# A change to a kernel

A Trainium2 kernel in raw Bass. Each change is traced through the code before it is run; then its result is given, and at the end why.

## The inputs

From the reference program:

~~~python
D_MODEL = 1024
BATCH = 1
SEQ = 256
DEPTH = 1
RET_HEADS = 8
RET_DK = 64
RET_DV = 128
DN_HEADS = 8
DN_DK = 128
DN_DV = 128
CHUNK = 128
SHORT_CONV = 4
FFN_CONV = 3
D_FF = 2816
ROPE_BASE = 10000.0
EPS = 1e-6
GN_EPS = 1e-5
RET_QK = RET_HEADS * RET_DK
RET_V = RET_HEADS * RET_DV
DN_QK = DN_HEADS * DN_DK
DN_V = DN_HEADS * DN_DV
SPLITS = (RET_QK, RET_QK, RET_V, RET_V, DN_QK, DN_QK, DN_V, DN_V, DN_HEADS, DN_HEADS, D_MODEL, D_MODEL)
D_IN = sum(SPLITS)
DN_CONV_CH = 2 * DN_QK + DN_V
DEPTH_2 = 2
N_META = 16
N_MIXERS = 2
EXPAND = 2
D_INNER = EXPAND * D_MODEL
RMS_EPS = 1e-6
N_RWKV_LAYERS = (DEPTH_2 + 1) // 2
N_MLA_LAYERS = DEPTH_2 // 2
RWKV_HEAD = 64
RWKV_HEADS = D_INNER // RWKV_HEAD
DECAY_LORA = 64
AAA_LORA = 64
RWKV_WIDTHS = (D_INNER, D_INNER, D_INNER, D_INNER, DECAY_LORA, AAA_LORA)
N_LERP = len(RWKV_WIDTHS)
RWKV_IN = sum(RWKV_WIDTHS)
GN_EPS_2 = 64e-5
MLA_HEADS = 16
QK_NOPE = 128
QK_ROPE = 64
V_HEAD = 128
Q_LORA = 512
KV_LORA = 256
Q_BLOCK = 128
def setup_inputs(seed=0):
    out = dict(first_inputs(seed))
    for name, value in second_inputs(seed + 1).items():
        if name != "x":
            out[name + "_2"] = value
    return out
def setup_inputs(seed=0):
    import zlib
    import numpy as np
    out = dict(_drawn_inputs(seed))
    spreads = {}
    factors = {'ffn_conv_b': 3.617,
     'rwkv_k_k_2': 3.21,
     'rwkv_ln_w_2': 2.977,
     'mla_q_norm_2': 5.043,
     'mla_kv_norm_2': 3.786,
     'rwkv_ln_b_2': 3.705}
    for name, (base, spread) in spreads.items():
        noise = np.random.default_rng([zlib.crc32(name.encode()), seed]).standard_normal(out[name].shape)
        drawn = base * np.exp(spread * noise) if base else spread * noise
        out[name] = __import__('jax').numpy.asarray(drawn.astype(out[name].dtype))
    for name, factor in factors.items():
        out[name] = (out[name] * factor).astype(out[name].dtype)
    return out
~~~

## The kernel

This version passes the check below. Parts that the changes do not touch are left out, as marked.

~~~python
from contextlib import ExitStack
import numpy as np
import concourse.bass as bass
from concourse import mybir
F32 = mybir.dt.float32
F32R = mybir.dt.float32r
ALU = mybir.AluOpType
ACT = mybir.ActivationFunctionType
AX_X = mybir.AxisListType.X
P = 128
D = 1024
DT = D // P
T1 = 256
# ... lines 14 to 16 left out
CH = 128
# ... lines 18 to 22 left out
RCH = [(0, META), (META, CH), (META + CH, CH)]
INNER = 2048
IT = INNER // P
AH = 16
LEVELS = 7
EPS = 1e-6
GN_EPS = 1e-5
# ... lines 30 to 43 stand in the diff
RW_G, RW_WLO = 3 * INNER, 4 * INNER
MLA_CKV, MLA_ROPE, MLA_G = 512, 768, 832
def weight_order():
    def tile(w, k, m, off=0):
# ... lines 48 to 89 left out
FILL = {"start": 1, "bonus": 1, "grams": 4, "gram0": 4, "first": 4}
for _l in range(1, LEVELS):
    FILL.update({f"y{_l}": 2, f"delta{_l}": 2 if _l <= 4 else 1})
# ... lines 93 to 98 left out
    names = list(FILL)
    n = RW_AHEAD + sum(RW_OUTS) * p + sum(FILL[x] for x in names[:names.index(slot) + 1])
    return min(n, sum(RW_OUTS) * PAIRS)
# ... lines 102 to 107 stand in the diff
    DN_FILL.update({f"y{_l}": 0 if _l == 4 else 2, f"delta{_l}": 1 if _l == 6 else 2})
DN_FILL.update({"wv": 1, "s": 1, "v1": 1})
assert sum(DN_FILL.values()) == DN_BLOCKS, sum(DN_FILL.values())
def dn_fill_end(g, slot):
    names = list(DN_FILL)
    return DN_BLOCKS * g + sum(DN_FILL[x] for x in names[:names.index(slot) + 1])
RET_FILL = {}
# ... lines 115 to 124 stand in the diff
    return sum(RET_FILL[x] for x in names[:names.index(slot) + 1])
NBLOCKS = len(weight_order())
NCHUNKS = -(-NBLOCKS // CB)
VECTORS = [("g_mix", 8), ("ret_norm_g", 8), ("dn_conv_w", 96), ("dn_norm_g", 1), ("g_ffn", 8),
# ... lines 129 to 131 left out
           ("mla_kv_norm_2", 2), ("a_log", 1), ("dt_bias", 1)]
VOFF, _at = {}, 0
for _name, _n in VECTORS:
    VOFF[_name] = _at
    _at += _n
# ... lines 137 to 199 left out
def build(nc, xT, metaT, wstream, vecs, consts, decays, wdbda, wlora, outT):
    ctx = ExitStack()
    with ctx:
# ... lines 203 to 205 left out
        def S(name):
            if name not in sems:
                sems[name] = ctx.enter_context(nc.semaphore(name))
            return sems[name]
# ... lines 210 to 216 left out
        sd = sb("sd", [P, T2])
# ... lines 218 to 220 left out
        def part(name, shape, dtype=F32R):
# ... lines 222 to 242 left out
        def area(at, *dims):
            n = int(np.prod(dims))
            assert at + n <= ARENA, (at, n)
            v = arena[:, at:at + n]
            if len(dims) == 2:
                v = v.rearrange("p (a b) -> p a b", a=dims[0])
            elif len(dims) == 3:
                v = v.rearrange("p (a b c) -> p a b c", a=dims[0], b=dims[1])
            elif len(dims) == 4:
                v = v.rearrange("p (a b c d) -> p a b c d", a=dims[0], b=dims[1], c=dims[2])
            taken[0] = at + n
            return v
        raw = area(0, 24, T1 + 3)
        dz, gr, gd = area(0, 8, T1), area(2048, 8, T1), area(4096, 8, T1)
        conv = area(6216, 24, T1)
        qkraw = area(taken[0], 8, T1)
        ro = qkraw
# ... lines 260 to 262 left out
        rgate = area(taken[0], 8, T1)
        assert taken[0] == AT_SCORES
        sT = area(taken[0], 2, 384)
        rn2 = area(taken[0], 512)
        sq2 = area(taken[0], 512)
        wdb = area(taken[0] + 8 * T1, 8, 16)
# ... lines 269 to 275 stand in the diff
        ATd = area(taken[0], 4, P)
        attn = area(taken[0], 4, P)
        Td = area(taken[0], 2, P)
# ... lines 279 to 283 left out
        rn2b = area(26712, 512)
# ... lines 285 to 359 left out
        bank = [ctx.enter_context(nc.psum_tensor(f"bank{i}", [P, 512], F32)) for i in range(8)]
        def C(name, n=P, rows_=P):
            return con[0:rows_, COFF[name]:COFF[name] + n]
        def V(name, t, rows_=P):
            return vec[0:rows_, VOFF[name] + t:VOFF[name] + t + 1]
        def eps_col(i):
            return con[:, COFF["eps"] + i:COFF["eps"] + i + 1]
# ... lines 367 to 390 left out
        first_units = len(unit_start)
# ... lines 392 to 415 left out
        def split_lo(engine, ops, i, signal):
            whole, hi, lo, c = unit(i)
            engine.wait_ge(loaded[c % SLOTS], 16 * (c // SLOTS + 1))
            engine.wait_ge(S("w_hi_ready"), i + 1)
            ops.tensor_tensor(lo, whole, hi.bitcast(F32), ALU.subtract).then_inc(S(signal), 1)
        @block.sync
        def _(sp):
            sp.dma_start(h[:, :, META:], xT).then_inc(S("x_loaded"), 16)
            first = COFF["mean128"]
            sp.dma_start(con[:, 0:first], consts[:, 0:first]).then_inc(S("con_first"), 16)
            sp.dma_start(vec[:, :], vecs).then_inc(S("vec_loaded"), 16)
            for c in range(NCHUNKS):
                before = (c - SLOTS) * CB
                if before in unit_at:
                    sp.wait_ge(S("w_lo_even"), unit_at[before] // 2 + 1)
                    sp.wait_ge(S("w_lo_odd"), unit_at[before] // 2 + 1)
                elif c >= SLOTS:
# ... lines 433 to 440 stand in the diff
            for half in range(2):
                sp.wait_ge(S("h_tile"), 32 + 4 * (half + 1))
                sp.dma_start(outT[:, 4 * half:4 * half + 4, :], h[:, 4 * half:4 * half + 4, META:]).then_inc(S("out_stored"), 16)
            sp.wait_ge(S("out_stored"), 32)
        @block.tensor
        def _(pe):
# ... lines 447 to 449 left out
            def weights(width=1):
                b = blk[0]
                c = b // CB
                if c > seen[0]:
                    seen[0] = c
                    pe.wait_ge(loaded[c % SLOTS], 16 * (c // SLOTS + 1))
# ... lines 456 to 458 left out
            def free_bank():
                if pn[0] >= 2:
                    pe.wait_ge(S("proj_taken"), pn[0] - 1)
# ... lines 462 to 464 left out
            def project(rhs, kt, T, signal=None, base=0):
# ... lines 466 to 470 left out
                ins.then_inc(S("proj_done"), 1)
            def project_split(x_hi, x_lo, kt, signal=None, base=0, T=T1):
# ... lines 473 to 487 left out
                ins.then_inc(S("proj_done"), 1)
            def project_tokens(lhs, kt, spans):
                b0 = blk[0]
                for t, (a, n) in enumerate(spans):
# ... lines 492 to 495 left out
                    ins.then_inc(S("proj_done"), 1)
# ... lines 497 to 531 left out
            ins.then_inc(S("dbda_done"), 1)
# ... lines 533 to 545 left out
            def ret_fill(slot):
                while ret_filled[0] < ret_fill_end(slot):
# ... lines 548 to 551 left out
                    if k == DT - 1:
                        ins.then_inc(S("proj_done"), 1)
                    ret_filled[0] += 1
            ret_scores(0)
            for hd in range(H1):
# ... lines 557 to 563 left out
                nc.tensor.matmul(o[:, 0:256], vtok[:, 0, hd * P:(hd + 1) * P], sT[:, hd % 2, 0:256], start=True, stop=False)
                nc.tensor.matmul(o[:, 128:256], vtok[:, 1, hd * P:(hd + 1) * P], sT[:, hd % 2, 256:384], start=False, stop=True)\
                    .then_inc(S("ret_out"), 1)
# ... lines 567 to 579 stand in the diff
                ins = nc.tensor.matmul(bank[3][:, 8 * j:8 * j + 8], rows[0:8, r, c * CH:(c + 1) * CH], C("ident", 8, 8),
                                       start=True, stop=True)
            ins.then_inc(S("cols_done"), 1)
            ret_fill("cols")
            pe.wait_ge(S("cols_taken"), 1)
            for n in range(8):
                pe.wait_ge(S("l2_sq"), n + 1)
                nc.tensor.matmul(bank[3][:, :], C("ones"), sq2, start=True, stop=True).then_inc(S("l2_sum"), 1)
# ... lines 588 to 590 left out
            def dn_fill(upto):
                while dn_filled[0] < upto:
# ... lines 593 to 599 left out
                    if k == DT - 1:
                        ins.then_inc(S("proj_done"), 1)
# ... lines 602 to 612 left out
            def dn_tiles(g):
                return [(2 * i + c, 2 * g + i, slice(c * CH, (c + 1) * CH)) for i in range(2) for c in range(2)]
            def dn_grams(g):
                for m, hd, t in dn_tiles(g):
                    nc.tensor.matmul(bank[5][:, m * P:(m + 1) * P], conv[:, hd, t], conv[:, 8 + hd, t], start=True, stop=True)
                for m, hd, t in dn_tiles(g):
                    nc.tensor.transpose(bank[6][:, m * P:(m + 1) * P], conv[:, 16 + hd, t], C("ident"))
                for m, hd, t in dn_tiles(g):
                    ins = nc.tensor.transpose(bank[7][:, m * P:(m + 1) * P], conv[:, hd, t], C("ident"))
                ins.then_inc(S("dn_grams"), 1)
            pe.wait_ge(S("l2_done"), 8)
            pe.wait_ge(S("cols_taken"), 1)
            dn_begin(0)
# ... lines 626 to 632 stand in the diff
                dn_fill(dn_fill_end(g, "first"))
                for l in range(1, LEVELS):
                    pe.wait_ge(S("dn_step"), 7 * g + l)
# ... lines 636 to 638 left out
                    for i in range(2):
                        ins = nc.tensor.transpose(bank[3][:, i * P:(i + 1) * P], U[:, 0, 2 * i:2 * i + 2, :].rearrange("p a b -> p (a b)"),
                                                  C("ident"))
# ... lines 642 to 689 left out
                nc.tensor.matmul(bank[6][:, :], C("mean128"), sq2, start=True, stop=True).then_inc(S("dn_var"), 1)
# ... lines 691 to 712 left out
            ins.then_inc(S("proj_done"), 1)
            filled = [0]
            current = [None]
            def fill(upto):
                while filled[0] < upto:
# ... lines 718 to 740 left out
                    if k == RW_OUTS[j] - 1:
                        ins.then_inc(S("proj_done"), 1)
# ... lines 743 to 745 left out
            def fill_out(n):
                for t, k, ends in out_blocks[outs_filled[0]:outs_filled[0] + n]:
                    if t < 2 and k == 0:
                        pe.wait_ge(S("proj_taken"), pn[0] - 1 + t)
# ... lines 750 to 752 left out
                    if ends:
                        ins.then_inc(S("proj_done"), 1)
# ... lines 755 to 819 left out
            def center(p):
                pe.wait_ge(S("rw_ys"), p + 1)
                nc.tensor.matmul(bank[5][:, 0:T2], C("center64"), ys, start=True, stop=True).then_inc(S("rw_centered"), 1)
            def variance(p):
                pe.wait_ge(S("rw_sq"), p + 1)
                nc.tensor.matmul(bank[6][:, 0:T2], C("mean64"), sqr, start=True, stop=True).then_inc(S("rw_var"), 1)
            pe.wait_ge(S("proj_taken"), pn[0])
# ... lines 827 to 911 left out
            pe.wait_ge(S("proj_taken"), pn[0] + 1)
# ... lines 913 to 929 left out
            nc.tensor.matmul(bank[3][:, 0:T2], C("perm"), kr[:, 0, :], start=True, stop=True).then_inc(S("kr_swapped"), 1)
# ... lines 931 to 936 left out
            def project_q(hd):
                if hd % 2 == 0:
                    project_split(cqn_hi, cqn_lo, 4, T=T2)
                    raw = pn[0]
                project_split(cqn_hi, cqn_lo, 4, T=T2)
                if hd % 2 == 0:
                    pe.wait_ge(S("proj_taken"), raw)
# ... lines 944 to 948 left out
            def scores(hd):
# ... lines 950 to 952 left out
                pe.wait_ge(S("proj_taken"), in_ready[hd])
# ... lines 954 to 1003 left out
        def _(act):
            taken_n = [0]
            parts_done = [0]
            chain = [0]
            def link(ins):
                chain[0] += 1
                ins.then_inc(S("act_chain"), 1)
                act.wait_ge(S("act_chain"), chain[0])
            def take(out, func=ACT.Copy, rows_=slice(0, P), n=T1, **kw):
                i = taken_n[0]
                taken_n[0] += 1
                act.wait_ge(S("proj_done"), i + 1 + parts_done[0])
                nc.scalar.activation(out, bank[i % 2][rows_, 0:n], func, **kw).then_inc(S("proj_taken"), 1)
            norm_n = [0]
            def norm_square(src, slot, T):
                nc.scalar.activation(sq[:, slot, 0:T], src, ACT.Square).then_inc(S("norm_sq"), 1)
# ... lines 1020 to 1031 left out
            def split_hi(upto):
                while split[0] < min(upto, len(unit_start)):
                    i = split[0]
                    split[0] += 1
                    whole, hi, _, c = unit(i)
                    act.wait_ge(loaded[c % SLOTS], 16 * (c // SLOTS + 1))
                    if i >= HALVES:
                        act.wait_ge(*unit_used(i - HALVES))
                    nc.scalar.activation(hi, whole, ACT.Copy).then_inc(S("w_hi_ready"), 1)
# ... lines 1041 to 1050 left out
            def take_and_square(out, slot, b=None):
# ... lines 1052 to 1055 left out
                act.wait_ge(S("proj_done"), i + 1 + parts_done[0])
                norm_square(b[:, 0:T2], slot, T2)
                nc.scalar.activation(out, b[:, 0:T2], ACT.Copy).then_inc(S("proj_taken"), 1)
# ... lines 1059 to 1062 left out
            split_hi(1)
            for t in range(DT):
                act.wait_ge(S("u_tile"), t + 1)
                nc.scalar.activation(in_hi[:, t, :], u[:, t, 0:T1], ACT.Copy).then_inc(S("u_hi_ready"), 1)
            split_hi(HALVES)
            act.wait_ge(S("vec_loaded"), 16)
            act.wait_ge(S("con_loaded"), 16)
# ... lines 1070 to 1098 stand in the diff
                    b = ret_took[0]
                    take((dz, gr)[b // 8][:, b % 8, :])
                    ret_took[0] += 1
            for hd in range(H1):
# ... lines 1103 to 1123 stand in the diff
                    ret_take("cols")
# ... lines 1125 to 1132 stand in the diff
                        .then_inc(S("l2_sq"), 1)
                else:
                    act.wait_ge(S("proj_taken"), taken_n[0])
                    nc.scalar.activation(dz, dz, ACT.Silu).then_inc(S("dz_ready"), 1)
                ret_take(f"l{n}")
            dn_took = [0]
            def dn_take(upto):
                while (dn_took[0] + 1) * DT <= upto:
                    b = dn_took[0]
                    take((gd, u)[b // 8][:, b % 8, 0:T1])
                    dn_took[0] += 1
            def dn_root(g):
                act.wait_ge(S("dn_var"), g + 1)
                nc.scalar.activation(rn2, bank[6][:, :], ACT.Sqrt, bias=eps_col(0)).then_inc(S("dn_sd"), 1)
            def dn_tokens(g):
                act.wait_ge(S("dn_grams"), g + 1)
                for i in range(2):
                    hd = 2 * g + i
                    for c in range(2):
                        m = 2 * i + c
                        nc.scalar.activation(vb[:, m, :], bank[6][:, m * P:(m + 1) * P], ACT.Copy, scale=cols[:, 8 * c + hd:8 * c + hd + 1])
                    nc.scalar.activation(kdec[:, i, :], bank[7][:, 2 * i * P:(2 * i + 1) * P], ACT.Copy, scale=cols[:, 32 + hd:33 + hd])
                    ins = nc.scalar.activation(kbg[:, i, :], bank[7][:, (2 * i + 1) * P:(2 * i + 2) * P], ACT.Copy,
                                               scale=cols[:, 40 + hd:41 + hd])
# ... lines 1157 to 1160 left out
            act.wait_ge(S("cols_taken"), 1)
            for g in range(4):
                act.wait_ge(S("dn_diff"), g + 1)
# ... lines 1164 to 1170 stand in the diff
                act.wait_ge(S("dn_turned"), g + 1)
                link(nc.scalar.activation(A2d, bank[2][:, :].rearrange("p (a b) -> p a b", a=4), ACT.Copy))
                dn_pack(g, 1)
                dn_take(dn_fill_end(g, "first"))
# ... lines 1175 to 1198 left out
                nc.scalar.activation(sq2, bank[5][:, :], ACT.Square).then_inc(S("dn_o_sq"), 1)
            dn_root(3)
            nc.scalar.activation(gr, gr, ACT.Sigmoid)
            nc.scalar.activation(gd, gd, ACT.Sigmoid).then_inc(S("gates_ready"), 1)
# ... lines 1203 to 1210 left out
            def up_silu(m):
                act.wait_ge(S("upc_ready"), m + 1)
                nc.scalar.activation(prod[:, m, :], upc[:, 2 * (m % 2), :], ACT.Silu).then_inc(S("up_silu"), 1)
# ... lines 1214 to 1227 left out
            act.wait_ge(S("proj_done"), taken_n[0] + 1 + parts_done[0])
# ... lines 1229 to 1232 left out
            nc.scalar.activation(lo[64:128, 1, :], bank[i % 2][64:128, 0:T2], ACT.Copy).then_inc(S("proj_taken"), 1)
            took = [0]
            def take_rwkv(q, j):
# ... lines 1236 to 1240 left out
                if j == R_K:
                    take(gin[:, q % 2, 2, :], n=T2)
                    act.wait_ge(S("proj_taken"), taken_n[0])
                    nc.scalar.activation(kk2, gin[:, q % 2, 2, :], ACT.Square, scale=V("rwkv_k_k_2", q)).then_inc(S("rw_kk2"), 1)
# ... lines 1245 to 1257 left out
                else:
                    i = taken_n[0]
                    taken_n[0] += 1
                    act.wait_ge(S("proj_done"), i + 1 + parts_done[0])
# ... lines 1262 to 1264 left out
                    nc.scalar.activation(gtanh, bank[i % 2][:, 0:T2], ACT.Tanh, scale=0.5).then_inc(S("proj_taken"), 1)
# ... lines 1266 to 1269 left out
            def exponentials(q):
# ... lines 1271 to 1274 left out
                nc.scalar.activation(Wp, dd, ACT.Exp, scale=-DECAY_C).then_inc(S("rw_w"), 1)
# ... lines 1276 to 1290 left out
            def square(p):
# ... lines 1292 to 1294 left out
                nc.scalar.activation(sqr, bank[5][:, 0:T2], ACT.Square).then_inc(S("rw_sq"), 1)
            def deviation(p):
# ... lines 1297 to 1299 left out
                nc.scalar.activation(sdn, bank[6][:, 0:T2], ACT.Sqrt, bias=eps_col(2)).then_inc(S("rw_sd"), 1)
# ... lines 1301 to 1413 left out
            def take_k_gate(hd):
# ... lines 1415 to 1421 left out
                act.wait_ge(S("proj_done"), i + 1 + parts_done[0])
# ... lines 1423 to 1425 left out
                nc.scalar.activation(atanh, bank[i % 2][:, 0:T2], ACT.Tanh, scale=0.5).then_inc(S("proj_taken"), 1)
# ... lines 1427 to 1451 left out
        def _(dve):
            chain = [0]
            V_ = nc.vector
            def link(ins):
                chain[0] += 1
                ins.then_inc(S("dve_chain"), 1)
                dve.wait_ge(S("dve_chain"), chain[0])
# ... lines 1459 to 1469 left out
            V_.memset(raw[:, :, 0:3], 0.0).then_inc(S("raw_zeroed"), 1)
# ... lines 1471 to 1474 left out
            def split_even(upto):
                while 2 * evens[0] < min(upto, len(unit_start)):
                    split_lo(dve, V_, 2 * evens[0], "w_lo_even")
                    evens[0] += 1
            split_even(1)
            for t in range(DT):
                dve.wait_ge(S("u_tile"), t + 1)
                dve.wait_ge(S("u_hi_ready"), t + 1)
                V_.tensor_tensor(in_lo[:, t, :], u[:, t, 0:T1], in_hi[:, t, :].bitcast(F32), ALU.subtract).then_inc(S("u_lo_ready"), 1)
            dve.wait_ge(S("con_loaded"), 16)
            split_even(8 + 2)
            dve.wait_ge(S("swapped"), 1)
            cosb, sinb = C("cos", T1), C("sin", T1)
            link(V_.tensor_tensor(qk, qkraw, over(cosb, 8), ALU.mult))
            for g in range(4):
                ins = V_.tensor_tensor(qkraw[:, 2 * g:2 * g + 2, :], bank[3 + g][:, :].rearrange("p (a b) -> p a b", a=2),
# ... lines 1491 to 1548 stand in the diff
                    n = 4 * s + g
                    dve.wait_ge(S("l2_sd"), n + 1)
                    rn = (rn2, rn2b)[n % 2]
                    link(V_.reciprocal(rn, rn))
                    cc = conv[:, 8 * s + 2 * g:8 * s + 2 * g + 2, :]
                    V_.scalar_tensor_tensor(out=cc, in0=cc, scalar=sc, in1=rn.rearrange("p (a b) -> p a b", a=2),
                                            op0=ALU.mult, op1=ALU.mult).then_inc(S("l2_done"), 1)
            dve.wait_ge(S("cols_taken"), 1)
            idd = over(C("ident"), 4)
            def dn_inverse(g, quarter):
# ... lines 1559 to 1561 left out
                V_.reciprocal(rn2[:, t], rn2[:, t]).then_inc(S("dn_inv"), 1)
            def dn_scale(g, i):
                dve.wait_ge(S("dn_inv"), 4 * g + 4)
                V_.scalar_tensor_tensor(out=conv[:, 16 + 2 * g + i, :], in0=bank[5][:, i * T1:(i + 1) * T1], scalar=V("dn_norm_g", 0),
                                        in1=rn2[:, i * T1:(i + 1) * T1], op0=ALU.mult, op1=ALU.mult).then_inc(S("dn_out"), 1)
            def dn_gate(g):
# ... lines 1568 to 1570 left out
                z = conv[:, 16 + 2 * g:18 + 2 * g, :]
                V_.tensor_tensor(z, z, dz[:, 2 * g:2 * g + 2, :], ALU.mult).then_inc(S("dn_gated"), 1)
            for g in range(4):
                dve.wait_ge(S("dn_bcast"), g + 1)
                if g >= 1:
                    dve.wait_ge(S("dn_e_ready"), g)
                for i in range(2):
                    hd = 2 * g + i
                    for c in range(2):
# ... lines 1580 to 1586 stand in the diff
                V_.tensor_tensor(ATd, bank[4][:, :].rearrange("p (a b) -> p a b", a=4), Ea, ALU.mult).then_inc(S("dn_A"), 1)
                dve.wait_ge(S("dn_A"), g + 1)
                link(V_.tensor_tensor(Ea, ATd, over(C("pair"), 4), ALU.mult))
                V_.tensor_tensor(first_halves(Upd[1]), by_bit1(Ea), by_bit1(over(C("ident"), 4)), ALU.add).then_inc(S("dn_step"), 1)
                for l in range(1, LEVELS):
# ... lines 1592 to 1596 left out
                    elif g >= 1 and l == 3:
                        dn_scale(g - 1, 0)
                    elif g >= 1 and l == 4:
                        dn_gate(g - 1)
                    elif l == 5:
# ... lines 1602 to 1608 stand in the diff
                    if l == LEVELS - 1:
                        ins = V_.tensor_tensor(Ud[:, :, 64:], odd, delta, ALU.subtract)
                    else:
                        ins = V_.tensor_tensor(after(Upd[(l + 1) % 2], l, 1), halves(odd, l), halves(delta, l), ALU.subtract)
# ... lines 1613 to 1615 left out
                    elif g >= 1 and l == 3:
                        dn_scale(g - 1, 1)
                    elif l == 4:
                        link(V_.tensor_tensor(Em, Em, over(C("causal"), 4), ALU.mult))
# ... lines 1620 to 1626 left out
            dve.wait_ge(S("proj_taken"), 68 + 16)
            link(V_.tensor_tensor(gd, gd, sq[:, :, 0:T1], ALU.mult))
            V_.tensor_tensor(gr, gr, gd, ALU.add).then_inc(S("merged"), 1)
            def add_to_h(outs, first, base):
                for b in range(DT):
                    if base:
                        split_even(down_units(b))
                    dve.wait_ge(S("proj_taken"), first + b + 1)
                    V_.tensor_tensor(h[:, b, META:], h[:, b, META:], outs[:, b, :], ALU.add).then_inc(S("h_tile"), 1)
# ... lines 1636 to 1640 left out
            for t in range(DT):
                dve.wait_ge(S("u_tile"), DT + t + 1)
                dve.wait_ge(S("u_hi_ready"), DT + t + 1)
                V_.tensor_tensor(u_lo[:, t, :], u[:, t, 0:T1], u_hi[:, t, :].bitcast(F32), ALU.subtract).then_inc(S("u_lo_ready"), 1)
            V_.memset(up[:, :, 0:2], 0.0).then_inc(S("up_zeroed"), 1)
            for m in range(FT + 1):
                if m < FT:
                    s = 2 * (m % 2)
                    split_even(first_units + 2 * m + 3)
                    dve.wait_ge(S("proj_taken"), 92 + 2 * m + 2)
# ... lines 1651 to 1653 left out
                    for tap in (2, 0, 1):
                        for j in range(2):
                            w = V("ffn_conv_w", tap * 44 + j * FT + m)
                            src, dst = up[:, s + j, tap:tap + T1], upc[:, s + j, :]
# ... lines 1658 to 1677 left out
            V_.tensor_tensor(dx[:, :, 1:], u[:, :, 0:T2 - 1], u[:, :, 1:], ALU.subtract).then_inc(S("dx_ready"), 1)
# ... lines 1679 to 1707 left out
            def feats_sums(q):
                sg = gin[:, q % 2, 0, :]
                dve.wait_ge(S("proj_taken"), p0 + 8 * q + R_A + 1)
# ... lines 1711 to 1716 left out
            def feats_decay(q):
                sg = gin[:, q % 2, 0, :]
                V_.tensor_tensor(fcol[:, q % 3], cs[:, META - 1:META + CH:CH], mids, ALU.add)
                V_.tensor_tensor(dd, cs, sg, ALU.subtract).then_inc(S("rw_cs"), 1)
            def feats_gain(q):
                link(V_.tensor_scalar(kp, gin[:, q % 2, 1, :], 1.0, V("rwkv_k_a_2", q), ALU.subtract, ALU.mult))
            def feats_key(q):
                dve.wait_ge(S("proj_taken"), p0 + 8 * q + R_K + 1)
# ... lines 1725 to 1730 left out
            def feats_bonus(q):
                dve.wait_ge(S("proj_taken"), p0 + 8 * q + R_R + 1)
                V_.scalar_tensor_tensor(out=tk, in0=gin[:, q % 2, 3, :], scalar=V("rwkv_r_k_2", q), in1=kp, op0=ALU.mult, op1=ALU.mult)
            def feats_norm(q, half):
                t = slice(half * T2 // 2, (half + 1) * T2 // 2)
                if half == 0:
                    dve.wait_ge(S("proj_taken"), p0 + 8 * q + R_KK + 1)
# ... lines 1738 to 1755 left out
            for p in range(PAIRS):
# ... lines 1757 to 1780 left out
                dve.wait_ge(S("proj_taken"), p0 + 8 * p + R_BONUS + 1)
                V_.tensor_tensor(bonv[:, p % 3, :], bonv[:, p % 3, :], gin[:, p % 2, 4, :], ALU.mult).then_inc(S("rw_bonus_taken"), 1)
                for l in range(1, LEVELS):
# ... lines 1784 to 1789 left out
                    if l == 1:
                        dve.wait_ge(S("proj_taken"), p0 + 8 * p + R_G + 1)
                        V_.scalar_tensor_tensor(out=gate[:, p % 3, :], in0=gtanh, scalar=1.0, in1=gate[:, p % 3, :],
                                                op0=ALU.add, op1=ALU.mult).then_inc(S("rw_gated"), 1)
# ... lines 1794 to 1837 left out
            def post(layer):
# ... lines 1839 to 1842 left out
                for t in range(DT):
                    if t == 0:
                        dve.wait_ge(S("proj_taken"), (n1, n_all)[layer])
                    link(V_.scalar_tensor_tensor(out=mixed[:, t, :], in0=mixed[:, t, :], scalar=V("norm_post_2", 8 * layer + t),
                                                 in1=rs[:, :], op0=ALU.mult, op1=ALU.mult))
                    V_.tensor_tensor(h[:, t, :], h[:, t, :], mixed[:, t, :], ALU.add).then_inc(S("h_tile"), 1)
# ... lines 1849 to 1860 left out
            V_.tensor_tensor(kr[:, 1, :], kr[:, 1, :], kr[:, 0, :], ALU.add).then_inc(S("kr_ready"), 1)
# ... lines 1862 to 1865 left out
            for full, hi, lo_, tiles in ((ckvn, ckvn_hi, ckvn_lo, 2), (u, u2_hi, u2_lo, DT), (cqn, cqn_hi, cqn_lo, 4)):
                if full is cqn:
                    dve.wait_ge(S("cq_ready"), 4)
                for t in range(tiles):
                    n += 1
                    dve.wait_ge(S("mla_hi"), n)
                    V_.tensor_tensor(lo_[:, t, :], full[:, t, :], hi[:, t, :].bitcast(F32), ALU.subtract).then_inc(S("mla_lo"), 1)
            split_even(ffn_end + HALVES)
            def rotate_q(hd):
# ... lines 1875 to 1878 left out
                V_.tensor_tensor(q[:, 2, :], q[:, 1, :], q[:, 0, :], ALU.add).then_inc(S("qr_ready"), 1)
            def gated(hd):
                g = hin[:, hd % 2, 2, :]
                dve.wait_ge(S("proj_taken"), gate_taken[hd])
                V_.scalar_tensor_tensor(out=g, in0=atanh, scalar=1.0, in1=g, op0=ALU.add, op1=ALU.mult).then_inc(S("at_gated"), 1)
# ... lines 1884 to 1892 left out
            for hd in range(AH):
# ... lines 1894 to 1899 left out
                V_.tensor_tensor(pr2[0:META, pb, :], bank[4][0:META, 0:T2], C("amask2", T2, META), ALU.add).then_inc(S("at_masked"), 1)
# ... lines 1901 to 1920 left out
        def _(pool):
# ... lines 1922 to 1939 left out
            for row, dst in ((2, xs[:, 2]), (3, xs[:, 3])):
# ... lines 1941 to 1944 left out
                nc.gpsimd.tensor_tensor(dst, dst, u[:, :, :], ALU.add).then_inc(S("lerped_pool"), 1)
# ... lines 1946 to 1962 left out
    for hd in range(AH):
# ... lines 1964 to 2003 left out
~~~

## The check

Each version is built for the chip and then run in the instruction-level simulator with its race detector on. The run must end, and the outputs must be finite and agree with the reference within bounds. A version can fail by a data race, a semaphore race, a deadlock, NaN or inf, wrong values, a read of memory that it has not written, or a refusal by the build. The simulator fills memory that was never written with NaN and refuses most reads of bytes that still belong to an earlier tile.

## Change 1, to the kernel above

~~~diff
--- before.py
+++ after.py
@@ -30,14 +30,14 @@
 GN_EPS_2 = 64e-5
 DECAY_C = float(np.exp(-0.5))
 SCALE_A = float(192 ** -0.5)
-ARENA = 33908
+ARENA = 31860
 AT_QK, AT_SCORES, AT_COLS = 14408, 20552, 26104
 MLA_END = 16240
 FFN_END = 2064 + (FT + DT) * T1
 CB = 16
 UB = 8
 HALVES = 3
-SLOTS = 5
+SLOTS = 6
 SPLITS = (512, 512, 1024, 1024, 1024, 1024, 1024, 1024, 8, 8, 1024, 1024)
 OFF = [int(v) for v in np.cumsum((0,) + SPLITS)]
 O_RQ, O_RK, O_RV, O_RG, O_DQ, O_DK, O_DV, O_DZ, O_DB, O_DA, O_GR, O_GD = OFF[:12]
@@ -102,6 +102,7 @@
 def outs_at(n):
     q, r = divmod(n, sum(RW_OUTS))
     return 8 * q + sum(1 for i in range(8) if sum(RW_OUTS[:i + 1]) <= r)
+CONV_FROM = (8, 0, 16)
 DN_BLOCKS = (8 + 8) * DT // 4
 DN_FILL = {"start": 5, "first": 3}
 for _l in range(1, LEVELS):
@@ -115,10 +116,10 @@
 for _h in range(8):
     RET_FILL.update({f"s{_h}": 2, f"o{_h}": 2})
 for _g in range(4):
-    RET_FILL.update({f"c{_g}": 2, f"v{_g}": 3})
+    RET_FILL.update({f"c{_g}": 3, f"v{_g}": 3})
 RET_FILL["cols"] = 4
 for _n in range(8):
-    RET_FILL[f"l{_n}"] = 9
+    RET_FILL[f"l{_n}"] = 8 + _n % 2
 assert sum(RET_FILL.values()) == 16 * DT, sum(RET_FILL.values())
 def ret_fill_end(slot):
     names = list(RET_FILL)
@@ -269,7 +270,9 @@
         rows = area(taken[0], 6, T1)
         cols = area(taken[0], 48)
         assert taken[0] == AT_COLS
-        decay = area(31860, 8, T1)
+        decay_parts = [area(AT_SCORES + HALVES * UB * P, 3, T1), area(AT_COLS + DT * T1 + HALVES * UB * P, 2, T1),
+                       area(AT_SCORES + 768 + 1024, 3, T1)]
+        decay = [part_[:, i, :] for part_ in decay_parts for i in range(part_.shape[1])]
         base = 6216 + 6144 + 2048
         Em = area(base, 4, P)
         Ea = area(taken[0], 4, P)
@@ -433,8 +436,14 @@
                     sp.wait_ge(S("proj_done"), last_reader[c - SLOTS])
                 sp.dma_start(ring[:, (c % SLOTS) * CB * P:(c % SLOTS + 1) * CB * P], wstream[c])\
                   .then_inc(loaded[c % SLOTS], 16)
-                if c == SLOTS:
-                    sp.dma_start(decay, decays.rearrange("p (a b) -> p a b", a=8)).then_inc(S("decay_loaded"), 16)
+                if c in (16, 384 // CB + SLOTS):
+                    by_head = decays.rearrange("p (a b) -> p a b", a=8)
+                    if c == 16:
+                        sp.dma_start(decay_parts[0], by_head[:, 0:3, :]).then_inc(S("decay_loaded"), 16)
+                        sp.dma_start(decay_parts[1], by_head[:, 3:5, :]).then_inc(S("decay_loaded"), 16)
+                    else:
+                        sp.wait_ge(S("proj_done"), 44)
+                        sp.dma_start(decay_parts[2], by_head[:, 5:8, :]).then_inc(S("decay_loaded"), 16)
                 if c == 1:
                     sp.dma_start(con[:, first:], consts[:, first:]).then_inc(S("con_loaded"), 16)
                     sp.dma_start(wdb, wdbda.rearrange("p (a b) -> p a b", a=8)).then_inc(S("wdb_loaded"), 16)
@@ -567,13 +576,15 @@
                 ret_fill(f"o{hd}")
             for g in range(4):
                 pe.wait_ge(S("ret_out_taken"), 2 * g + 2)
-                if g >= 1:
-                    pe.wait_ge(S("ret_normed"), g)
-                nc.tensor.matmul(bank[7][:, :], C("center128"), ro[:, 2 * g:2 * g + 2, :], start=True, stop=True)\
+                if g >= 2:
+                    pe.wait_ge(S("ret_normed"), g - 1)
+                nc.tensor.matmul(bank[7 - 3 * (g % 2)][:, :], C("center128"), ro[:, 2 * g:2 * g + 2, :], start=True, stop=True)\
                     .then_inc(S("ret_centered"), 1)
                 ret_fill(f"c{g}")
                 pe.wait_ge(S("ret_sq"), g + 1)
-                nc.tensor.matmul(bank[2][:, :], C("mean128"), sq2, start=True, stop=True).then_inc(S("ret_var"), 1)
+                if g >= 2:
+                    pe.wait_ge(S("ret_sd"), g - 1)
+                nc.tensor.matmul(bank[2 + 4 * (g % 2)][:, :], C("mean128"), sq2, start=True, stop=True).then_inc(S("ret_var"), 1)
                 ret_fill(f"v{g}")
             pe.wait_ge(S("rows_ready"), 1)
             for j, (r, c) in enumerate(((0, 0), (0, 1), (2, 0), (2, 1), (3, 0), (4, 1))):
@@ -626,7 +637,7 @@
             for g in range(4):
                 dn_fill(dn_fill_end(g, "start"))
                 pe.wait_ge(S("dn_A"), g + 1)
-                pe.wait_ge(S("dn_eg"), g + 1)
+                pe.wait_ge(S("dn_exp"), 2 * g + 2)
                 for m in range(4):
                     ins = nc.tensor.transpose(bank[2][:, m * P:(m + 1) * P], ATd[:, m, :], C("ident"))
                 ins.then_inc(S("dn_turned"), 1)
@@ -1070,29 +1081,41 @@
             for b in range(8):
                 split_hi(b + HALVES)
                 take(qkraw[:, b, :])
-            split_hi(8 + HALVES)
             for g in range(2):
                 for t in range(2):
                     take(vtok[:, t, g * 512:(g + 1) * 512], n=512)
+                if g == 0:
+                    split_hi(8 + HALVES)
+            def take_conv(b):
+                i = taken_n[0]
+                taken_n[0] += 1
+                act.wait_ge(S("proj_done"), i + 1)
+                nc.scalar.activation(raw[:, b, 3:], bank[i % 2][:, 0:T1], ACT.Copy)
+                w = V("dn_conv_w", 72 + CONV_FROM[b // 8] + b % 8)
+                nc.scalar.activation(conv[:, b, :], bank[i % 2][:, 0:T1], ACT.Copy, scale=w).then_inc(S("proj_taken"), 1)
+            def conv_silu(s):
+                act.wait_ge(S("conv_done"), s + 1)
+                nc.scalar.activation(conv[:, 8 * s:8 * s + 8, :], conv[:, 8 * s:8 * s + 8, :], ACT.Silu)\
+                    .then_inc(S("conv_silu"), 1)
             act.wait_ge(S("raw_zeroed"), 1)
             for b in range(24):
                 split_hi(8 + b + HALVES)
-                take(raw[:, b, 3:])
+                take_conv(b)
             for b in range(8):
                 split_hi(min(32 + b + HALVES, first_units))
-                take(rgate[:, b, :], ACT.Silu)
-            act.wait_ge(S("dbda_done"), 1)
-            nc.scalar.activation(rows[0:8, 0, :], bank[2][0:8, 0:T1], ACT.Sigmoid)
-            nc.scalar.activation(rows[0:8, 1, :], bank[2][0:8, T1:2 * T1], ACT.Identity, bias=V("dt_bias", 0, 8))\
-                .then_inc(S("row_y"), 1)
-            act.wait_ge(S("row_abs"), 1)
-            link(nc.scalar.activation(rows[0:8, 5, :], rows[0:8, 5, :], ACT.Exp))
-            nc.scalar.activation(rows[0:8, 5, :], rows[0:8, 5, :], ACT.Ln, bias=1.0)
-            nc.scalar.activation(sd[0:8, 0:1], V("a_log", 0, 8), ACT.Exp).then_inc(S("row_ln"), 1)
-            for s in range(3):
-                act.wait_ge(S("conv_done"), s + 1)
-                nc.scalar.activation(conv[:, 8 * s:8 * s + 8, :], conv[:, 8 * s:8 * s + 8, :], ACT.Silu)\
-                    .then_inc(S("conv_silu"), 1)
+                take(rgate[:, b, :])
+                if b == 0:
+                    act.wait_ge(S("dbda_done"), 1)
+                    nc.scalar.activation(rows[0:8, 0, :], bank[2][0:8, 0:T1], ACT.Sigmoid)
+                    nc.scalar.activation(rows[0:8, 1, :], bank[2][0:8, T1:2 * T1], ACT.Identity, bias=V("dt_bias", 0, 8))\
+                        .then_inc(S("row_y"), 1)
+                elif b == 3:
+                    act.wait_ge(S("row_abs"), 1)
+                    link(nc.scalar.activation(rows[0:8, 5, :], rows[0:8, 5, :], ACT.Exp))
+                    nc.scalar.activation(rows[0:8, 5, :], rows[0:8, 5, :], ACT.Ln, bias=1.0)
+                    nc.scalar.activation(sd[0:8, 0:1], V("a_log", 0, 8), ACT.Exp).then_inc(S("row_ln"), 1)
+                elif b in (5, 6):
+                    conv_silu(b - 5)
             ret_took = [0]
             def ret_take(slot):
                 while (ret_took[0] + 1) * DT <= ret_fill_end(slot):
@@ -1103,21 +1126,26 @@
                 act.wait_ge(S("ret_out"), hd + 1)
                 nc.scalar.activation(ro[:, hd, :], bank[5 + hd % 2][:, 0:T1], ACT.Copy).then_inc(S("ret_out_taken"), 1)
                 ret_take(f"o{hd}")
+                if hd == 2:
+                    act.wait_ge(S("proj_taken"), 44)
+                    nc.scalar.activation(rgate, rgate, ACT.Silu).then_inc(S("conv_silu"), 1)
+                elif hd == 4:
+                    conv_silu(2)
             act.wait_ge(S("rows_g"), 1)
             nc.scalar.activation(rows[0:8, 3, 0:CH], rows[0:8, 3, 0:CH], ACT.Exp)
             nc.scalar.activation(rows[0:8, 4, :], rows[0:8, 2, :], ACT.Exp).then_inc(S("rows_exp"), 1)
             for g in range(4):
                 act.wait_ge(S("ret_centered"), g + 1)
-                nc.scalar.activation(sq2, bank[7][:, :], ACT.Square).then_inc(S("ret_sq"), 1)
+                nc.scalar.activation(sq2, bank[7 - 3 * (g % 2)][:, :], ACT.Square).then_inc(S("ret_sq"), 1)
                 ret_take(f"c{g}")
                 act.wait_ge(S("ret_var"), g + 1)
-                if g >= 1:
-                    act.wait_ge(S("ret_normed"), g)
-                nc.scalar.activation(rn2, bank[2][:, :], ACT.Sqrt, bias=eps_col(1)).then_inc(S("ret_sd"), 1)
+                if g >= 2:
+                    act.wait_ge(S("ret_normed"), g - 1)
+                nc.scalar.activation((rn2, rn2b)[g % 2], bank[2 + 4 * (g % 2)][:, :], ACT.Sqrt, bias=eps_col(1)).then_inc(S("ret_sd"), 1)
                 ret_take(f"v{g}")
             act.wait_ge(S("cols_done"), 1)
             nc.scalar.activation(cols, bank[3][:, 0:48], ACT.Copy).then_inc(S("cols_taken"), 1)
-            act.wait_ge(S("conv_silu"), 3)
+            act.wait_ge(S("conv_silu"), 4)
             for n in range(8):
                 if n == 0:
                     nc.scalar.activation(sq2, conv[:, 0:2, :].rearrange("p a b -> p (a b)"), ACT.Square).then_inc(S("l2_sq"), 1)
@@ -1125,8 +1153,8 @@
                 act.wait_ge(S("l2_sum"), n + 1)
                 if n >= 2:
                     act.wait_ge(S("l2_done"), n - 1)
-                if n == 0:
-                    act.wait_ge(S("ret_normed"), 4)
+                if n < 2:
+                    act.wait_ge(S("ret_normed"), 3 + n)
                 nc.scalar.activation((rn2, rn2b)[n % 2], bank[3][:, :], ACT.Sqrt, bias=eps_col(0)).then_inc(S("l2_sd"), 1)
                 if n < 7:
                     nc.scalar.activation(sq2, conv[:, 2 * n + 2:2 * n + 4, :].rearrange("p a b -> p (a b)"), ACT.Square)\
@@ -1164,7 +1192,7 @@
                 nc.scalar.activation(Em, Em, ACT.Exp).then_inc(S("dn_exp"), 1)
                 for i in range(2):
                     ins = nc.scalar.activation(eg[:, i, :], bank[2][:, i * T1 + P:(i + 1) * T1], ACT.Exp)
-                ins.then_inc(S("dn_eg"), 1)
+                ins.then_inc(S("dn_exp"), 1)
                 if g >= 1:
                     dn_root(g - 1)
                 dn_take(dn_fill_end(g, "start"))
@@ -1491,58 +1519,62 @@
                                        over(sinb, 2), ALU.mult)
             link(ins)
             V_.tensor_tensor(qk, qk, qkraw, ALU.add).then_inc(S("qk_ready"), 1)
-            for s, first in enumerate((8, 0, 16)):
+            def rows_abs():
+                dve.wait_ge(S("row_y"), 1)
+                link(V_.tensor_scalar(rows[0:8, 5, :], rows[0:8, 1, :], -1.0, None, ALU.mult))
+                link(V_.tensor_tensor(rows[0:8, 5, :], rows[0:8, 5, :], rows[0:8, 1, :], ALU.min))
+                V_.tensor_scalar(rows[0:8, 1, :], rows[0:8, 1, :], 0.0, None, ALU.max).then_inc(S("row_abs"), 1)
+            def rows_decay():
+                dve.wait_ge(S("row_ln"), 1)
+                dve.wait_ge(S("row_abs"), 1)
+                link(V_.tensor_tensor(rows[0:8, 1, :], rows[0:8, 1, :], rows[0:8, 5, :], ALU.add))
+                link(V_.tensor_scalar(rows[0:8, 1, :], rows[0:8, 1, :], sd[0:8, 0:1], -1.0, ALU.mult, ALU.mult))
+                link(V_.memset(rows[0:8, 5, :], 1.0))
+                for c in range(2):
+                    t = slice(c * CH, (c + 1) * CH)
+                    ins = V_.tensor_tensor_scan(rows[0:8, 2, t], rows[0:8, 5, t], rows[0:8, 1, t], 0.0, ALU.mult, ALU.add)
+                link(ins)
+                V_.tensor_scalar(rows[0:8, 3, 0:CH], rows[0:8, 2, 0:CH], rows[0:8, 2, CH - 1:CH], -1.0, ALU.subtract, ALU.mult)\
+                    .then_inc(S("rows_g"), 1)
+            for s, first in enumerate(CONV_FROM):
                 ahead = 8 + 8 * (s + 1) + 2
                 split_even(ahead)
                 dve.wait_ge(S("proj_taken"), 12 + 8 * (s + 1))
-                for n, tap in enumerate((3, 0, 1, 2)):
+                for n, tap in enumerate((0, 1, 2)):
                     split_even(min(ahead + 2 * n + 2, first_units))
                     for b in range(8):
                         w = V("dn_conv_w", tap * 24 + first + b)
                         src, dst = raw[:, 8 * s + b, tap:tap + T1], conv[:, 8 * s + b, :]
-                        if tap == 3:
-                            ins = V_.tensor_scalar(dst, src, w, None, ALU.mult)
-                        else:
-                            ins = V_.scalar_tensor_tensor(out=dst, in0=src, scalar=w, in1=dst, op0=ALU.mult, op1=ALU.add)
+                        ins = V_.scalar_tensor_tensor(out=dst, in0=src, scalar=w, in1=dst, op0=ALU.mult, op1=ALU.add)
                     if tap != 2:
                         link(ins)
+                    if s == 2 and tap == 1:
+                        rows_abs()
                 ins.then_inc(S("conv_done"), 1)
-            dve.wait_ge(S("row_y"), 1)
-            link(V_.tensor_scalar(rows[0:8, 5, :], rows[0:8, 1, :], -1.0, None, ALU.mult))
-            link(V_.tensor_tensor(rows[0:8, 5, :], rows[0:8, 5, :], rows[0:8, 1, :], ALU.min))
-            V_.tensor_scalar(rows[0:8, 1, :], rows[0:8, 1, :], 0.0, None, ALU.max).then_inc(S("row_abs"), 1)
-            dve.wait_ge(S("row_ln"), 1)
-            dve.wait_ge(S("row_abs"), 1)
-            link(V_.tensor_tensor(rows[0:8, 1, :], rows[0:8, 1, :], rows[0:8, 5, :], ALU.add))
-            link(V_.tensor_scalar(rows[0:8, 1, :], rows[0:8, 1, :], sd[0:8, 0:1], -1.0, ALU.mult, ALU.mult))
-            link(V_.memset(rows[0:8, 5, :], 1.0))
-            for c in range(2):
-                t = slice(c * CH, (c + 1) * CH)
-                ins = V_.tensor_tensor_scan(rows[0:8, 2, t], rows[0:8, 5, t], rows[0:8, 1, t], 0.0, ALU.mult, ALU.add)
-            link(ins)
-            V_.tensor_scalar(rows[0:8, 3, 0:CH], rows[0:8, 2, 0:CH], rows[0:8, 2, CH - 1:CH], -1.0, ALU.subtract, ALU.mult)\
-                .then_inc(S("rows_g"), 1)
-            dve.wait_ge(S("decay_loaded"), 16)
+            split_even(first_units)
+            rows_decay()
             for hd in range(H1):
+                dve.wait_ge(S("decay_loaded"), 32 if hd < 5 else 48)
                 dve.wait_ge(S("ret_scores"), hd + 1)
                 if hd >= 2:
                     dve.wait_ge(S("ret_out"), hd - 1)
-                V_.tensor_tensor(sT[:, hd % 2, 0:256], bank[3 + hd % 2][:, 0:256], decay[:, hd, :], ALU.mult)
-                V_.tensor_tensor(sT[:, hd % 2, 256:384], bank[3 + hd % 2][:, 256:384], decay[:, hd, 0:128], ALU.mult)\
+                V_.tensor_tensor(sT[:, hd % 2, 0:256], bank[3 + hd % 2][:, 0:256], decay[hd], ALU.mult)
+                V_.tensor_tensor(sT[:, hd % 2, 256:384], bank[3 + hd % 2][:, 256:384], decay[hd][:, 0:128], ALU.mult)\
                     .then_inc(S("ret_decayed"), 1)
             dve.wait_ge(S("rows_exp"), 1)
             V_.scalar_tensor_tensor(out=rows[0:8, 4, :], in0=rows[0:8, 4, :], scalar=-1.0, in1=rows[0:8, 0, :],
                                     op0=ALU.mult, op1=ALU.mult).then_inc(S("rows_ready"), 1)
             for g in range(4):
                 dve.wait_ge(S("ret_sd"), g + 1)
-                link(V_.reciprocal(rn2, rn2))
+                rn = (rn2, rn2b)[g % 2]
+                link(V_.reciprocal(rn, rn))
                 for i in range(2):
                     hd = 2 * g + i
-                    ins = V_.scalar_tensor_tensor(out=ro[:, hd, :], in0=bank[7][:, i * T1:(i + 1) * T1], scalar=V("ret_norm_g", hd),
-                                                  in1=rn2[:, i * T1:(i + 1) * T1], op0=ALU.mult, op1=ALU.mult)
+                    ins = V_.scalar_tensor_tensor(out=ro[:, hd, :], in0=bank[7 - 3 * (g % 2)][:, i * T1:(i + 1) * T1],
+                                                  scalar=V("ret_norm_g", hd), in1=rn[:, i * T1:(i + 1) * T1], op0=ALU.mult, op1=ALU.mult)
                 ins.then_inc(S("ret_normed"), 1)
             dve.wait_ge(S("ret_normed"), 4)
-            dve.wait_ge(S("proj_taken"), 44)
+            dve.wait_ge(S("conv_silu"), 3)
             V_.tensor_tensor(ro, ro, rgate, ALU.mult).then_inc(S("ret_gated"), 1)
             for s, sc in ((0, 1.0), (1, float(DN_SCALE))):
                 for g in range(4):
@@ -1580,7 +1612,7 @@
                         ins = V_.tensor_scalar(Em[:, 2 * i + c, :], bank[2][:, i * T1 + c * P:i * T1 + (c + 1) * P],
                                                cols[:, 16 + 8 * c + hd:17 + 8 * c + hd], 0.0, ALU.subtract, ALU.min)
                 ins.then_inc(S("dn_diff"), 1)
-                dve.wait_ge(S("dn_exp"), g + 1)
+                dve.wait_ge(S("dn_exp"), 2 * g + 1)
                 link(V_.tensor_tensor(Ea, Em, over(C("strict"), 4), ALU.mult))
                 link(V_.tensor_tensor(Ea, Ea, bank[3][:, :].rearrange("p (a b) -> p a b", a=4), ALU.mult))
                 dve.wait_ge(S("dn_keys"), g + 1)
@@ -1602,7 +1634,7 @@
                         dve.wait_ge(S("dn_grams"), g + 1)
                         V_.tensor_tensor(attn, bank[5][:, :].rearrange("p (a b) -> p a b", a=4), Em, ALU.mult)
                     elif l == 6:
-                        dve.wait_ge(S("dn_eg"), g + 1)
+                        dve.wait_ge(S("dn_exp"), 2 * g + 2)
                         V_.tensor_tensor(qd, conv[:, 8 + 2 * g:10 + 2 * g, CH:], eg, ALU.mult).then_inc(S("dn_e_ready"), 1)
                     dve.wait_ge(S("dn_delta"), 6 * g + l)
                     odd, delta = Upd[l % 2][:, 1], bank[4][:, 0:2 * P].rearrange("p (g n) -> p g n", g=4)
~~~

### Trace

1. Hunks in order.
- Constants: ARENA 33908 to 31860, SLOTS 5 to 6, CONV_FROM, RET_FILL counts.
- Decay table: one arena area becomes three parts.
- SP: three decay DMAs on `decay_loaded`, at chunks 16 and 30.
- PE: retention norm alternates banks 7/4 and 2/6; the `dn_eg` wait becomes `dn_exp`.
- ACT: `take_conv` applies tap 3 from PSUM; row work and the first two conv Silus move into the rgate loop, the third to hd 4; rgate Silu moves to hd 2; norm slots are rn2/rn2b.
- DVE: three taps, `rows_abs`/`rows_decay`, new decay waits, alternating norm, `dn_exp` counts.

2. Space. The arena loses 2048 columns, 8192 bytes per partition if 4-byte. The ring gains 16*128 = 2048 columns. The net is zero. One semaphore is added for the sixth slot and `dn_eg` goes. `area` asserts `at + n <= ARENA`; the largest new end is 26104+2048+3072+512 = 31736, below 31860. Some other phases' areas are unprinted. `taken[0]` is altered by the parts, but `base` is explicit for the next area, Em.

3. Do the parts overlap live bytes? sT is 20552..21320, rn2 ends at 21832, sq2 at 22344, wdb is 24392..24520, rows 24520..26056, cols to 26104. Part 0 is 23624..24392, ending where wdb begins. Part 2 is 22344..23112, past sq2. Its address lies within the span of HALVES*UB*P = 3072 columns after AT_SCORES, apparently the split weights, so it waits for `proj_done` 44: 8 qk + 4 vtok + 24 conv + 8 rgate projections, which include all the split ones of this phase. Part 1 starts past the corresponding span after AT_COLS. Declarations of the halves are left out; the offsets agree with this layout.

4. Can `decay_loaded` 32 be met by a mixture of three DMAs? The Trainium skill's DMA page warns that two DMAs in flight on one semaphore can fill each other's count, and completion is not FIFO per issuer. SP puts no wait on `decay_loaded` before the third. However, chunk 30 reuses chunk 24's slot (30-6), blocks 384..399. These follow 64+64+192+64 = 384 first blocks, so they are the first 16 blocks of `ret_fill`. For these plain blocks SP takes `sp.wait_ge(S("proj_done"), last_reader[c - SLOTS])`, apparently 46.

5. Slots s0,o0..s3,o3 hold 2 each, 16 in all, so projection 46 ends in `ret_fill("o3")`, after hd 3's output matmuls. Those consume sT, hence `ret_decayed`, hence DVE passed `decay_loaded` 32 for hd 0. At that time only two DMAs could have been issued. The third is therefore ordered after the first two, and hd 4 needs a count already reached. For hd 5..7, 48 requires all three. No circular wait: o3 does not need part 2, and PE has chunks 24..29 resident.

6. Conv. `take_conv` copies bank to `raw[:, b, 3:]`, then scales the same bank into conv. V index 72 + first + b%8 is tap 3's former index 3*24 + first + b. Only the second activation increments `proj_taken`; ScalarE is strict FIFO per the skill's PSUM page, so the earlier write and read precede it, and PE's bank reuse is covered. DVE waits 20, 28, 36 before accumulating, and links taps 0 and 1. The padding is covered by `raw_zeroed` and by DVE's own memset.

7. Deadlock among splits and rows? At s=2, DVE runs split_even(36) and (38) before `rows_abs`; the latter needs unit 36, so `w_hi_ready` 37. ACT reaches split_hi(37) at rgate b=2, before its `row_abs` wait at b=3. Unit 36's hi needs unit 33 used, which needs no later DVE work. After ACT's `row_ln`, DVE's tap 2 needs split_even(40), unit 38, `w_hi_ready` 39, reached at b=4. At b=5 and b=6 ACT waits conv_done 1 and 2, long available. conv_done 3 is awaited at hd 4, and hd 4's `ret_out` already requires DVE to be past the convs.

8. ACT at b=0 waits `dbda_done`. If PE computed dbda after all rgate projections, free_bank would stop PE two outputs ahead and both would hang. The rgate projection lines are left out; dbda stands at lines 497 to 532, with 533 to 545 unseen after it. The order cannot be read, and no printed line shows the hang.

9. Overwrites of raw: dz covers columns 0..2048, inside raw blocks 0..7, gr blocks 7..15. First dz take is at slot o1, whose `ret_out` requires `ret_decayed`, after all DVE convolution. Order holds.

10. conv_silu increments, all by ACT: 1, 2 for convs, 3 for rgate at hd 2, 4 for conv 2 at hd 4. DVE's 3 means rgate Silu complete; ACT's 4 precedes the l2 squares. The rgate in-place Silu follows its own `proj_taken` 44 wait.

11. Retention banks. Odd g uses bank 4 for centering, last used by hd 7's scores, read before `ret_decayed` 8. Bank 6 held hd 7's output; `ret_sq` 2 follows ACT's output copies. g=2 rewrites bank 7 after `ret_normed` 1 and bank 2 after `ret_sd` 1; g=3 has 2 and 2. ACT overwrites rn2 at g=2 after `ret_normed` 1. sq2 is rewritten only after the previous `ret_var`. l2 n=0 waits 3 (rn2 last used at g=2), n=1 waits 4 (rn2b at g=3).

12. rn2b at 26712 is first written at ret g=1, after PE's split projections, which PE issues before the scores. Fills: 32 + 24 + 4 + 4*8+4*9 = 128 = 16*8, matching the assert. At l1, output 9 starts at block 72 and needs output 7, which ends at 64 and is taken at `ret_take("l0")`. Progress holds.

13. dn_exp rises twice per g from ACT: Em gives 2g+1, eg 2g+2. DVE's mask waits 2g+1; PE's bank 2 overwrite and DVE's qd wait 2g+2. All match.

14. Operands: DVE keeps one PSUM tensor input per instruction; ACT scale is a [128,1] column. Legal.

15. Forecast: a pass. The riskiest new access is the decay table through one semaphore; the chunk-24 `last_reader` wait orders the third DMA. Residual risk lies in the unseen dbda position and arena layout.

Verdict before the run: it passes the check (chance of passing: 77 in 100).

### Result

The version passed the check. It also gave the right result on a Trainium2 chip.

## Why change 1 passed

A near version failed with a data race:

~~~text
PsumBankConflict: PSUM bank conflict (core 0): Activation READ(bank5) and the earlier PE WRITE(bank5) both use PSUM bank 5, partitions 0-31, and nothing orders them: the earlier instruction is PE instruction #1089 and engine Activation is only synchronized with PE instructions through #1080.
Prior Instruction I-1654 :  PE Matmult wait:S[ret_out_taken]>=2 out=[dt.float32@bank5_set:[[512, 128], [1, 512]]] in=[dt.float32@arena_set+12360:[[31860, 128], [1, 512]], dt.float32@con_set+387:[[5299, 128], [1, 128]]] start_tensor_calc=True stop_tensor_calc=True tile_size=(128, 128) tile_position=(0, 0)  update:S[ret_centered]++1
[cut]
~~~

From that version to this one:

~~~diff
--- before.py
+++ after.py
@@ -579,5 +579,5 @@
                 if g >= 2:
                     pe.wait_ge(S("ret_normed"), g - 1)
-                nc.tensor.matmul(bank[5 + 2 * (g % 2)][:, :], C("center128"), ro[:, 2 * g:2 * g + 2, :], start=True, stop=True)\
+                nc.tensor.matmul(bank[7 - 3 * (g % 2)][:, :], C("center128"), ro[:, 2 * g:2 * g + 2, :], start=True, stop=True)\
                     .then_inc(S("ret_centered"), 1)
                 ret_fill(f"c{g}")
@@ -1137,5 +1137,5 @@
             for g in range(4):
                 act.wait_ge(S("ret_centered"), g + 1)
-                nc.scalar.activation(sq2, bank[5 + 2 * (g % 2)][:, :], ACT.Square).then_inc(S("ret_sq"), 1)
+                nc.scalar.activation(sq2, bank[7 - 3 * (g % 2)][:, :], ACT.Square).then_inc(S("ret_sq"), 1)
                 ret_take(f"c{g}")
                 act.wait_ge(S("ret_var"), g + 1)
@@ -1571,5 +1571,5 @@
                 for i in range(2):
                     hd = 2 * g + i
-                    ins = V_.scalar_tensor_tensor(out=ro[:, hd, :], in0=bank[5 + 2 * (g % 2)][:, i * T1:(i + 1) * T1],
+                    ins = V_.scalar_tensor_tensor(out=ro[:, hd, :], in0=bank[7 - 3 * (g % 2)][:, i * T1:(i + 1) * T1],
                                                   scalar=V("ret_norm_g", hd), in1=rn[:, i * T1:(i + 1) * T1], op0=ALU.mult, op1=ALU.mult)
                 ins.then_inc(S("ret_normed"), 1)
~~~

The easiest place to break was the second centering bank. The g = 0 matmul waits only for `ret_out_taken` 2, while ACT may still be copying later heads from `bank[5 + hd % 2]`, that is banks 5 and 6. The rule comes from the PSUM page and the message: two engines on one bank and quadrant must be ordered, whatever the addresses.

`bank[7 - 3 * (g % 2)]` gives 7, 4, 7, 4, which no output copy reads. Bank 4 last held head 7's scores, read by DVE before the eighth `ret_decayed`. Head 7's output matmuls consume that `sT`, so PE has to be past that read, though PE's wait line is left out. Reuse at g = 2 and 3 is held by `pe.wait_ge(S("ret_normed"), g - 1)`.

The near version wrote `bank[5 + 2 * (g % 2)]`, bank 5 at g = 0. Its message shows that matmul, `wait:S[ret_out_taken]>=2`, against an ACT read of bank 5 synchronized with PE only through #1080, before #1089. The ACT instruction is cut; likely it is head 6's copy into `ro`. The earlier kernel centered every g in bank 7, which kept it clear of that copy.

The trace in hindsight. The forecast was right. Step 11 decided the banks: it recounts correctly for bank 4, bank 6, `ret_normed` and `ret_sd`. It does not say why g = 0 must avoid bank 5, the place where the near version failed, and step 15 named the decay semaphore as riskiest instead. Steps 3, 4 and 8 rest on left-out lines (layout of the halves, `last_reader`, place of dbda), step 2 guesses the sixth `loaded` semaphore, and step 11 relies on an unprinted PE wait for `ret_decayed`. The pass settles step 8's doubt about a hang.

To carry over. When a change alternates PSUM banks for a matmul, list which engine may still be reading each new bank at the count the matmul waits for, and check that the wait covers the last such read.
